# Recurrent and short-convolution mixing block with gated feed-forward, two sequence halves

A Trainium2 kernel in Tile, and a series of changes to it. Each change is traced through the code, then its result is given.

For each half of 1024 columns, `in_phase` runs twelve units (eight gated recurrences, four short convolutions) on products of split F32R weights, and `sweeps` then forms the output projection as seven block products whose operand sums are prepared in DRAM. `up_phase` and a second `sweeps` do the same for the gated feed-forward, and a final norm scales the result into `yT`. TensorE and nc.sync issue in the order of the code, while the other engines are scheduled by tracked dependences. Stores are queued with `defer` and issued by `tick`, which runs after each weight load (those of the first two products of the first half excepted), so a store's count of ticks fixes its place among the loads on nc.sync. Pages come from tags with fixed slots (28 "act", 7 "tmp", 10 "w", 2 "wr"), and a slot is free again once the last access of its tile is done.

## The inputs

The reference program's inputs, by name, type and shape:

~~~text
x: float32 [1, 2048, 1024]
norm1_g: float32 [1, 1024]
w_in: float32 [1, 1024, 3584]
lru_conv_w: float32 [1, 4, 1024]
lru_conv_b: float32 [1, 1024]
lru_wa: float32 [1, 16, 64, 64]
lru_ba: float32 [1, 1024]
lru_wx: float32 [1, 16, 64, 64]
lru_bx: float32 [1, 1024]
lru_lambda: float32 [1, 1024]
sc_conv_w: float32 [1, 3, 512]
w_out: float32 [1, 1536, 1024]
norm2_g: float32 [1, 1024]
w_up: float32 [1, 1024, 6144]
ffn_conv_w: float32 [1, 3, 6144]
w_down: float32 [1, 3072, 1024]
final_g: float32 [1024]
~~~

## The kernel

This version passes the check below.

~~~python
from contextlib import ExitStack
import concourse.bass as bass
import concourse.tile as tile
from concourse import mybir
from concourse._compat import with_exitstack
F32 = mybir.dt.float32
F32R = mybir.dt.float32r
AF = mybir.ActivationFunctionType
ALU = mybir.AluOpType
P = 128
D = 1024
S = 2048
KC = D // P
T = 1024
NB = 512
NH = S // T
NLRU = 8
NSC = 4
NFF = 24
UNITS = [(u[0], int(u[1])) for u in "L0 L1 S0 L2 L3 S1 L4 L5 S2 L6 L7 S3".split()]
EPS = 1e-6
HP = 120
HW = 90
WARM = 11
NOUT = NLRU + NSC
NI = NFF // 2
NO = NOUT // 2
W_OPS = ["W21", "W11", "W22", "W12"]
S_OPS = ["S1", "S2", "S3", "S4"]
F_OPS = ["B11", "B21", "B22", "T1", "T2", "T3", "T4"]
SWEEPS = [
    ("W11", "B11", True),
    ("S1", "T1", False),
    ("S2", "T2", True),
    ("W12", "B21", False),
    ("S3", "T3", True),
    ("S4", "B22", False),
    ("W22", "T4", True),
]
TAKEN = [
    [("11", 1, False)],
    [("12", 1, False), ("22", -1, False)],
    [("12", 1, False)],
    [("11", 1, True)],
    [("22", -1, True)],
    [("12", 1, True)],
    [("21", -1, True)],
]
PLACE = {"11": (0, 0), "12": (0, 1), "21": (1, 0), "22": (1, 1)}
O_G1, O_G2, O_GF = 0, 8, 16
O_LCW = 24
O_LCB = O_LCW + 32
O_BA = O_LCB + 8
O_BX = O_BA + 8
O_LAM = O_BX + 8
O_SCW = O_LAM + 8
O_FCW = O_SCW + 12
NPAR = O_FCW + 144
@with_exitstack
def block_kernel(
    ctx: ExitStack,
    tc: tile.TileContext,
    xT: bass.AP,
    w_in: bass.AP,
    w_gate: bass.AP,
    w_out: bass.AP,
    w_up: bass.AP,
    w_down: bass.AP,
    par: bass.AP,
    yT: bass.AP,
):
    nc = tc.nc
    ctx.enter_context(tc.manual_schedule(engines={mybir.EngineType.PE, mybir.EngineType.SP}))
    cp = ctx.enter_context(tc.tile_pool(name="cp", bufs=1))
    sb = ctx.enter_context(tc.tile_pool(name="sb", bufs=1))
    ub = ctx.enter_context(tc.tile_pool(name="ub", bufs=1))
    dr = ctx.enter_context(tc.tile_pool(name="dr", bufs=1, space=bass.MemoryType.DRAM))
    pp = ctx.enter_context(tc.tile_pool(name="pp", bufs=8, space=bass.MemoryType.PSUM))
    prm = cp.tile([P, NPAR], F32, name="prm")
    nc.sync.dma_start(prm, par)
    ones = cp.tile([P, P], F32, name="ones")
    nc.gpsimd.memset(ones, 1.0 / D)
    ones_r = cp.tile([P, P], F32R, name="ones_r")
    nc.scalar.activation(ones_r, ones, AF.Copy)
    eps = cp.tile([P, 1], F32, name="eps")
    nc.gpsimd.memset(eps, EPS)
    c8 = cp.tile([P, NLRU], F32, name="c8")
    nc8 = cp.tile([P, NLRU], F32, name="nc8")
    xl_halo = cp.tile([P, NLRU, 3], F32, name="xl_halo")
    h_last = cp.tile([P, NLRU], F32, name="h_last")
    p_halo = cp.tile([P, NSC, 2], F32, name="p_halo")
    u_halo = cp.tile([P, 2 * NFF, 2], F32, name="u_halo")
    def blocks(name, ops, n):
        return {o: [dr.tile([P, 2, NB], F32, name=f"{name}_{o}_{k}") for k in range(n // 2)] for o in ops}
    y_d = [blocks(f"y_d{h}", F_OPS, NO) for h in range(NH)]
    f_d = [blocks(f"f_d{h}", F_OPS, NI) for h in range(NH)]
    so_d = blocks("so_d", S_OPS, NO)
    sd_d = blocks("sd_d", S_OPS, NI)
    x2_d = [[dr.tile([2, P, T], F32, name=f"x2_d{h}_{m}") for m in range(KC // 2)] for h in range(NH)]
    x3_d = [dr.tile([2, P, T], F32, name=f"x3_d{m}") for m in range(KC // 2)]
    def col(o):
        return prm[:, o : o + 1]
    def page(name, tag, bufs):
        return sb.tile([P, 2, NB], F32, name=name, tag=tag, bufs=bufs)
    def act(name):
        return page(name, "act", 28)
    def wpage(name):
        return page(name, "w", 10)
    def tmp(name):
        return page(name, "tmp", 7)
    def big(name, side):
        return ub.tile([P, T + 3], F32, name=name, tag="ab"[side], bufs=2)
    def raw_tile(name):
        return sb.tile([P, 6, NB], F32, name=name, tag="wr", bufs=2)
    def pst(name):
        return pp.tile([P, NB], F32, name=name, tag="ps")
    def pst2(name):
        return [pst(f"{name}_b{b}") for b in range(T // NB)]
    def flat(t):
        return t.rearrange("p a b -> p (a b)")
    def r32(ap):
        return ap.bitcast(F32R)
    def blk(b):
        return slice(b * NB, (b + 1) * NB)
    def decay_rates():
        z = cp.tile([P, NLRU], F32, name="dz")
        t = cp.tile([P, NLRU], F32, name="dt")
        e = cp.tile([P, NLRU], F32, name="de")
        s2 = cp.tile([P, NLRU], F32, name="ds2")
        lam = prm[:, O_LAM : O_LAM + NLRU]
        nc.vector.tensor_scalar(z, lam, -1.0, None, ALU.mult)
        nc.vector.tensor_tensor(z, z, lam, ALU.max)
        nc.scalar.activation(t, z, AF.Tanh, scale=1.0 / 16.0)
        nc.vector.tensor_scalar(e, t, 1.0, None, ALU.add)
        nc.vector.reciprocal(e, e)
        nc.vector.tensor_scalar(t, t, -1.0, 1.0, ALU.mult, ALU.add)
        nc.vector.tensor_tensor(e, e, t, ALU.mult)
        for _ in range(3):
            nc.vector.tensor_tensor(e, e, e, ALU.mult)
        nc.vector.tensor_scalar(t, e, 2.0, None, ALU.add)
        nc.vector.reciprocal(t, t)
        nc.vector.tensor_tensor(t, t, e, ALU.mult)
        nc.vector.tensor_tensor(s2, t, t, ALU.mult)
        nc.vector.tensor_scalar(e, s2, 1.0 / 21.0, None, ALU.mult)
        for k in range(9, 0, -1):
            nc.vector.scalar_tensor_tensor(e, e, 1.0 / (2 * k + 1), s2, ALU.add, ALU.mult)
        nc.vector.scalar_tensor_tensor(e, e, 1.0, t, ALU.add, ALU.mult)
        nc.vector.tensor_scalar(t, lam, -1.0, 0.0, ALU.mult, ALU.max)
        nc.vector.scalar_tensor_tensor(t, e, 2.0, t, ALU.mult, ALU.add)
        nc.vector.tensor_scalar(c8, t, 8.0, None, ALU.mult)
        nc.vector.tensor_scalar(nc8, t, -8.0, None, ALU.mult)
    waiting = []
    def defer(n, dst, src):
        waiting.append([n, dst, src])
    def tick():
        for w in waiting:
            w[0] -= 1
        due = [w for w in waiting if w[0] <= 0]
        waiting[:] = [w for w in waiting if w[0] > 0]
        for _, dst, src in due:
            nc.sync.dma_start(dst, src)
    def split(hi, lo, src):
        nc.scalar.activation(r32(hi), src, AF.Copy)
        nc.vector.tensor_tensor(r32(lo), src, hi, ALU.subtract)
    def mm3(ps, w, x, first, last):
        (whi, wlo), (xhi, xlo) = w, x
        for i, (a, b) in enumerate(((whi, xhi), (whi, xlo), (wlo, xhi))):
            nc.tensor.matmul(ps, r32(a), r32(b), start=(first and i == 0), stop=(last and i == 2))
    gate_raw = {}
    def load_parts(src, name, parts, gate=None):
        tile_ = raw_tile(f"wr_{name}")
        raw = flat(tile_)
        hi = flat(wpage(f"wh_{name}"))
        lo = flat(wpage(f"wl_{name}"))
        n = T // parts
        for i in range(parts):
            ks = slice(i * n, (i + 1) * n)
            nc.sync.dma_start(raw[:, ks], src[:, ks])
            with tc.high_priority(offset=HW):
                split(hi[:, ks], lo[:, ks], raw[:, ks])
            if gate is not None and i == 0:
                gate_raw[gate] = tile_[:, 4, : 2 * P]
                nc.sync.dma_start(gate_raw[gate], w_gate[gate])
            yield hi, lo
    def load_weights(src, name, gate=None):
        out = next(load_parts(src, name, 1, gate))
        tick()
        return out
    def wcol(hl, k):
        s = slice(k * P, (k + 1) * P)
        return hl[0][:, s], hl[1][:, s]
    def product_step(ps, w, x, first, last):
        (whi, wlo), (xhi, xlo) = w, x
        for i, (a, b) in enumerate(((whi, xhi), (whi, xlo), (wlo, xhi))):
            for t in range(T // NB):
                nc.tensor.matmul(
                    ps[t], r32(a), r32(b[:, blk(t)]), start=(first and i == 0), stop=(last and i == 2)
                )
    def product(ps, wts, acts):
        n = len(acts)
        for k in range(n):
            product_step(ps, wcol(wts, k), acts[k], k == 0, k == n - 1)
    def add_square(acc, src, first, name, eng):
        if first:
            nc.scalar.activation(acc, src, AF.Square)
        else:
            sq = flat(tmp(f"sq_{name}"))[:, : src.shape[-1]]
            nc.scalar.activation(sq, src, AF.Square)
            eng.tensor_tensor(acc, acc, sq, ALU.add)
    def mean_split(acc, name):
        n = acc.shape[-1]
        hi = flat(tmp(f"rh_{name}"))[:, :n]
        lo = flat(tmp(f"rl_{name}"))[:, :n]
        with tc.high_priority(offset=HP):
            split(hi, lo, acc)
        return hi, lo
    def inv_rms(acc, name, parts=None):
        n = acc.shape[-1]
        terms = parts or mean_split(acc, name)
        pss = [pst(f"ms_{name}_{t}") for t in range(0, n, NB)]
        for i, x in enumerate(terms):
            for b, p in enumerate(pss):
                nc.tensor.matmul(p, ones_r, r32(x[:, blk(b)]), start=i == 0, stop=i == len(terms) - 1)
        with tc.high_priority(offset=HP):
            y = flat(tmp(f"ry_{name}"))[:, :n]
            for b, p in enumerate(pss):
                nc.scalar.activation(y[:, blk(b)], p, AF.Abs_reciprocal_sqrt, bias=eps)
                nc.vector.scalar_tensor_tensor(acc[:, blk(b)], p, EPS, y[:, blk(b)], ALU.add, ALU.mult)
            nc.vector.scalar_tensor_tensor(acc, acc, -0.5, y, ALU.mult, ALU.mult)
            nc.vector.scalar_tensor_tensor(acc, acc, 1.5, y, ALU.add, ALU.mult)
        return acc
    def with_halo(name, n, half, store, side):
        t = big(name, side)
        if half == 0:
            nc.gpsimd.memset(t[:, 0:n], 0.0)
        else:
            nc.gpsimd.tensor_copy(t[:, 0:n], store)
        return t
    def keep_halo(t, n, half, store):
        if half < NH - 1:
            nc.gpsimd.tensor_copy(store, t[:, T : T + n])
    def conv(dst, src, taps, o_w, bias=None):
        last = taps - 1
        if bias is None:
            nc.scalar.activation(dst, src[:, last : last + T], AF.Copy, scale=col(o_w + last))
        else:
            nc.scalar.activation(dst, src[:, last : last + T], AF.Identity, scale=col(o_w + last), bias=bias)
        for k in range(last - 1, -1, -1):
            nc.vector.scalar_tensor_tensor(dst, src[:, k : k + T], col(o_w + k), dst, ALU.mult, ALU.add)
    def lru_conv(c, half, ps, rs):
        xl = with_halo(f"xl{half}_{c}", 3, half, xl_halo[:, c, :], c % 2)
        evac(xl[:, 3 : 3 + T], ps, rs)
        keep_halo(xl, 3, half, xl_halo[:, c, :])
        cv = flat(act(f"cv{half}_{c}"))
        conv(cv, xl, 4, O_LCW + 4 * c, bias=col(O_LCB + c))
        xc = (flat(act(f"xch{half}_{c}")), flat(act(f"xcl{half}_{c}")))
        split(xc[0], xc[1], cv)
        return xc, cv
    def lru_gate(c, half, ps, rs):
        g = flat(act(f"g{half}_{c}"))
        evac(g, ps, rs)
        return g
    def gate_weights(c, half):
        raw = gate_raw[c]
        gw = flat(act(f"gw{half}_{c}"))
        hi, lo = gw[:, 0 : 2 * P], gw[:, 2 * P : 4 * P]
        with tc.high_priority(offset=HW):
            split(hi, lo, raw)
        return hi, lo
    def lru_gates(c, half, xc, gw):
        pss = []
        for g, name in enumerate("ri"):
            ps = pst2(f"z{name}{half}_{c}")
            product_step(ps, wcol(gw, g), xc, True, True)
            pss.append(ps)
        return pss
    def lru_scan(c, half, cv, g, ps_r, ps_i):
        n = f"{half}_{c}"
        r, i, a = (flat(act(f"{x}{n}")) for x in "ria")
        with tc.high_priority(offset=HP):
            for dst, ps, o in ((r, ps_r, O_BA), (i, ps_i, O_BX)):
                for b, p in enumerate(ps):
                    nc.scalar.activation(dst[:, blk(b)], p, AF.Sigmoid, bias=col(o + c))
        nc.vector.tensor_tensor(i, i, cv, ALU.mult)
        m = cv
        nc.scalar.activation(a, r, AF.Exp, scale=nc8[:, c : c + 1])
        nc.scalar.activation(m, r, AF.Tanh, scale=c8[:, c : c + 1])
        nc.scalar.activation(r, a, AF.Square)
        nc.vector.scalar_tensor_tensor(m, r, 1.0, m, ALU.add, ALU.mult)
        nc.scalar.activation(m, m, AF.Sqrt)
        nc.vector.tensor_tensor(i, i, m, ALU.mult)
        h = r
        init = 0.0 if half == 0 else h_last[:, c : c + 1]
        nc.vector.tensor_tensor_scan(h, a, i, init, ALU.mult, ALU.add)
        if half < NH - 1:
            nc.gpsimd.tensor_copy(h_last[:, c : c + 1], h[:, T - 1 : T])
        nc.scalar.activation(g, g, AF.Gelu_apprx_tanh)
        nc.vector.tensor_tensor(h, g, h, ALU.mult)
        return h
    def in_product(o, half, acts):
        ps = pst2(f"zin{half}_{o}")
        product(ps, load_weights(w_in[o], f"in{half}_{o}", o - NLRU if NLRU <= o < 2 * NLRU else None), acts)
        return ps
    def evac(dst, ps, rs):
        with tc.high_priority(offset=HP):
            for b, p in enumerate(ps):
                nc.vector.tensor_tensor(dst[:, blk(b)], p, rs[:, blk(b)], ALU.mult)
    def sc_first(s, half, acts, rs, ps):
        cc = flat(act(f"cc{half}_{s}"))
        evac(cc, ps, rs)
        ps = in_product(24 + s, half, acts)
        pr = with_halo(f"pr{half}_{s}", 2, half, p_halo[:, s, :], 0)
        evac(pr[:, 2 : 2 + T], ps, rs)
        nc.vector.tensor_tensor(pr[:, 2 : 2 + T], pr[:, 2 : 2 + T], cc, ALU.mult)
        keep_halo(pr, 2, half, p_halo[:, s, :])
        return pr
    def sc_second(s, half, acts, rs, pr):
        ps = in_product(16 + s, half, acts)
        sbt = flat(act(f"sb{half}_{s}"))
        evac(sbt, ps, rs)
        cv = flat(act(f"sv{half}_{s}"))
        conv(cv, pr, 3, O_SCW + 3 * s)
        nc.vector.tensor_tensor(cv, cv, sbt, ALU.mult)
        return cv
    def x_prep(half, k, parts=1):
        x = (flat(act(f"x{half}_{k}")) if half == 0 else big(f"x{half}_{k}", k % 2))[:, :T]
        hi = flat(act(f"xh{half}_{k}"))
        lo = flat(act(f"xl{half}_{k}"))
        g = col(O_G1 + k)
        n = T // parts
        for i in range(parts):
            ts = slice(i * n, (i + 1) * n)
            nc.sync.dma_start(x[:, ts], xT[k, :, half * T + i * n : half * T + (i + 1) * n])
            nc.scalar.activation(r32(hi[:, ts]), x[:, ts], AF.Copy, scale=g)
            nc.vector.scalar_tensor_tensor(r32(lo[:, ts]), x[:, ts], g, hi[:, ts], ALU.mult, ALU.subtract)
        return hi, lo, x
    def x_square(half, k, acc, x):
        add_square(acc, x, k == 0, f"a{half}_{k}", nc.vector)
    def first_product(unit):
        kind, c = unit
        return c if kind == "L" else 20 + c
    def in_phase(half, acts, acc, between):
        if half == 0:
            acts = []
            loads = [load_parts(w_in[o], f"in{half}_{o}", KC // 2, g) for o, g in ((0, None), (NLRU, 0))]
            wts = [None, None]
            pss = [pst2(f"zin{half}_{o}") for o in (0, NLRU)]
            xs = []
            for k in range(KC):
                for i, ld in enumerate(loads):
                    wts[i] = next(ld, wts[i])
                hi, lo, x = x_prep(half, k, 2 if k == 0 else 1)
                acts.append((hi, lo))
                xs.append(x)
                for ps, wt in zip(pss, wts):
                    product_step(ps, wcol(wt, k), acts[k], k == 0, k == KC - 1)
            for k in range(KC):
                x_square(half, k, acc, xs[k])
        else:
            pss = [in_product(o, half, acts) for o in (0, NLRU)]
        parts = mean_split(acc, f"a{half}")
        gw = gate_weights(0, half)
        ps_2 = in_product(1, half, acts) if half == 0 else None
        rs = inv_rms(acc, f"a{half}", parts)
        xc, cv = lru_conv(0, half, pss[0], rs)
        if half == 0:
            decay_rates()
        cur = (xc, cv, lru_gate(0, half, pss[1], rs))
        ps_n = None
        for n, (kind, c) in enumerate(UNITS):
            nxt = UNITS[n + 1] if n + 1 < len(UNITS) else None
            if kind == "L":
                if len(cur) < 3:
                    cur = (*cur, lru_gate(c, half, in_product(NLRU + c, half, acts), rs))
                xc, cv, g = cur
                ps_n = ps_2 or in_product(first_product(nxt), half, acts)
                ps_2 = None
                ps_g = in_product(NLRU + nxt[1], half, acts) if n == 0 else None
                if n > 0:
                    gw = gate_weights(c, half)
                gates = lru_gates(c, half, xc, gw)
                if nxt[0] == "L":
                    cur = lru_conv(nxt[1], half, ps_n, rs)
                    if ps_g is not None:
                        cur = (*cur, lru_gate(nxt[1], half, ps_g, rs))
                y = lru_scan(c, half, cv, g, *gates)
            else:
                pr = sc_first(c, half, acts, rs, ps_n)
                y = sc_second(c, half, acts, rs, pr)
                if nxt is not None:
                    ps_n = in_product(first_product(nxt), half, acts)
                    cur = lru_conv(nxt[1], half, ps_n, rs)
            if n % 2 == 0:
                put(y_d[half], 4, n // 2, "B11", y[:, blk(0)])
                even = y
            else:
                c, d = flat(tmp(f"yc{half}_{n}")), flat(tmp(f"yd{half}_{n}"))
                combine(y_d[half], 4, n // 2, even, y, c, d)
            between(n)
    def put(dst, when, i, op, src):
        defer(when, dst[op][i // 2][:, i % 2, :], src)
    def combine(dst, when, i, a, b, c, d):
        t0, t1 = blk(0), blk(1)
        nc.vector.tensor_tensor(c[:, t0], a[:, t0], a[:, t1], ALU.subtract)
        nc.vector.tensor_tensor(d[:, t0], b[:, t1], a[:, t1], ALU.subtract)
        nc.vector.scalar_tensor_tensor(c[:, t1], c[:, t0], -1.0, b[:, t1], ALU.mult, ALU.subtract)
        nc.vector.scalar_tensor_tensor(d[:, t1], c[:, t1], -1.0, b[:, t0], ALU.mult, ALU.subtract)
        for op, src in zip(
            ("T1", "T2", "B21", "T3", "B22", "T4"), (c[:, t0], c[:, t1], b[:, t0], d[:, t0], b[:, t1], d[:, t1])
        ):
            put(dst, when, i, op, src)
    def add_squares(acc, t, i, r, name):
        a = acc[:, blk(t)]
        sq = tmp(f"sq_{name}_{t}_{i}")
        nc.scalar.activation(flat(sq), flat(r), AF.Square)
        if i == 0:
            nc.vector.tensor_tensor(a, sq[:, 0, :], sq[:, 1, :], ALU.add)
        else:
            nc.vector.tensor_tensor(a, a, sq[:, 0, :], ALU.add)
            nc.vector.tensor_tensor(a, a, sq[:, 1, :], ALU.add)
    def res_page(name, side):
        return ub.tile([P, 2, NB], F32, name=name, tag="ab"[side], bufs=2)
    def x_residual(half, alloc):
        def get(key, p):
            mh, t = PLACE[key]
            r = alloc(key, f"xr{half}_{key}_{p}")
            c = 4 * mh + 2 * p
            o = half * T + t * NB
            nc.sync.dma_start(r, xT[c : c + 2, :, o : o + NB].rearrange("m p c -> p m c"))
            return r
        return get
    def store_pair(dst, t, r, when=1):
        defer(when, dst[:, :, blk(t)].rearrange("m p c -> p m c"), r)
    def h_prep(half, k, rs):
        a = big(f"ha{half}_{k}", 0)[:, :T]
        b = big(f"hb{half}_{k}", 0)[:, :T]
        for t, kk in ((a, k), (b, k + 4)):
            nc.sync.dma_start(t, x2_d[half][kk // 2][kk % 2])
            nc.vector.scalar_tensor_tensor(t, t, col(O_G2 + kk), rs, ALU.mult, ALU.mult)
        c = flat(tmp(f"hc{half}_{k}"))
        q = flat(tmp(f"hq{half}_{k}"))[:, :NB]
        t0, t1 = blk(0), blk(1)
        nc.vector.tensor_tensor(c[:, t0], a[:, t0], a[:, t1], ALU.subtract)
        nc.vector.scalar_tensor_tensor(c[:, t1], c[:, t0], -1.0, b[:, t1], ALU.mult, ALU.subtract)
        nc.vector.tensor_tensor(a[:, t1], b[:, t1], a[:, t1], ALU.subtract)
        nc.vector.scalar_tensor_tensor(q, c[:, t1], -1.0, b[:, t0], ALU.mult, ALU.subtract)
        out = {}
        for t, names in ((a, ("B11", "T3")), (b, ("B21", "B22")), (c, ("T1", "T2"))):
            hi, lo = act(f"hh{names[0]}{half}_{k}"), act(f"hl{names[0]}{half}_{k}")
            split(flat(hi), flat(lo), t)
            for i, n in enumerate(names):
                out[n] = (hi[:, i, :], lo[:, i, :])
        t4 = act(f"ht{half}_{k}")
        split(t4[:, 0, :], t4[:, 1, :], q)
        out["T4"] = (t4[:, 0, :], t4[:, 1, :])
        return out
    def up_weights(half, j):
        n = f"up{half}_{j}"
        raw = raw_tile(f"wr_{n}")
        for dst, ch in ((raw[:, 1:4:2, :], j), (raw[:, 0:3:2, :], NFF + j)):
            nc.sync.dma_start(dst, w_up[ch].rearrange("p (h c) -> p h c", h=2))
        tick()
        def two(lo_i, hi_i, name):
            src = raw[:, lo_i : hi_i + 1 : hi_i - lo_i, :]
            hi, lo = wpage(f"wh{name}_{n}"), wpage(f"wl{name}_{n}")
            split(hi, lo, src)
            return [(hi[:, i, :], lo[:, i, :]) for i in range(2)]
        def add(o, a, b):
            nc.vector.tensor_tensor(raw[:, o, :], raw[:, a, :], raw[:, b, :], ALU.add)
        add(4, 2, 0)
        w11, s1 = two(1, 4, "a")
        add(5, 4, 1)
        w12, s2 = two(3, 5, "b")
        add(1, 1, 0)
        s3, w22 = two(1, 2, "c")
        add(0, 5, 3)
        d = wpage(f"whd_{n}")
        split(d[:, 0, :], d[:, 1, :], raw[:, 0, :])
        return {"W11": w11, "W12": w12, "W22": w22, "S1": s1, "S2": s2, "S3": s3, "S4": (d[:, 0, :], d[:, 1, :])}
    class Pair:
        def __init__(self, half, j, hs, wt):
            self.half, self.j, self.hs, self.wt = half, j, hs, wt
            self.x, self.a, self.c = None, None, None
        def run(self, ps, w, x, first, last):
            hi, lo = self.wt[w]
            for k in range(4):
                s = slice(k * P, (k + 1) * P)
                f, l = first and k == 0, last and k == 3
                for i, (p, o) in enumerate(((hi, 0), (hi, 1), (lo, 0))):
                    nc.tensor.matmul(
                        ps,
                        r32(p[:, s]),
                        r32(self.hs[k][x][o]),
                        start=f and i == 0,
                        stop=l and i == 2,
                        skip_group_check=True,
                    )
        def copy(self, dst):
            with tc.high_priority(offset=HP):
                nc.scalar.activation(dst, self.x, AF.Copy)
        def add(self, dst, ps):
            with tc.high_priority(offset=HP):
                nc.vector.tensor_tensor(dst, ps, dst, ALU.add)
        def begin(self):
            n = f"{self.half}_{self.j}"
            self.ug = with_halo(f"ug{n}", 2, self.half, u_halo[:, self.j, :], 0)
            self.un = with_halo(f"un{n}", 2, self.half, u_halo[:, NFF + self.j, :], 1)
            self.g = [self.ug[:, 2 + b * NB : 2 + (b + 1) * NB] for b in range(2)]
            self.n = [self.un[:, 2 + b * NB : 2 + (b + 1) * NB] for b in range(2)]
            self.x = pst(f"zx{n}")
            self.run(self.x, "W11", "B11", True, False)
            self.copy(self.g[0])
        def sum1(self):
            self.c = pst(f"zc{self.half}_{self.j}")
            self.run(self.c, "S1", "T1", True, False)
        def second(self):
            a = pst(f"za{self.half}_{self.j}")
            self.run(a, "W12", "B21", True, True)
            self.add(self.g[0], a)
        def middle(self, between):
            self.run(self.x, "S2", "T2", False, False)
            self.copy(self.g[1])
            between()
            self.run(self.x, "S3", "T3", False, False)
            self.copy(self.n[1])
            self.add(self.n[1], self.c)
        def fourth(self):
            self.run(self.x, "W22", "T4", False, True)
            self.copy(self.n[0])
            keep_halo(self.un, 2, self.half, u_halo[:, NFF + self.j, :])
        def end(self):
            self.run(self.c, "S4", "B22", False, True)
            self.add(self.g[1], self.c)
            keep_halo(self.ug, 2, self.half, u_halo[:, self.j, :])
    even = []
    def up_rest(half, j, ug, un):
        cg, cu = flat(tmp(f"cg{half}_{j}")), flat(tmp(f"cu{half}_{j}"))
        conv(cu, un, 3, O_FCW + 3 * (NFF + j))
        conv(cg, ug, 3, O_FCW + 3 * j)
        nc.scalar.activation(cg, cg, AF.Gelu_apprx_tanh)
        nc.vector.scalar_tensor_tensor(cu, cg, -1.0, cu, ALU.mult, ALU.mult)
        when = {NFF - 2: 3, NFF - 1: 6}.get(j, 1)
        if j % 2 == 0:
            put(f_d[half], when, j // 2, "B11", cu[:, blk(0)])
            even.append(cu)
        else:
            combine(f_d[half], when, j // 2, even.pop(), cu, cg, flat(tmp(f"tt{half}_{j}")))
    def up_phase(half, hs, between):
        wts = [up_weights(half, 0), up_weights(half, 1)]
        cur = Pair(half, 0, hs, wts[0])
        cur.begin()
        cur.sum1()
        for j in range(NFF):
            if j + 2 < NFF:
                wts.append(up_weights(half, j + 2))
            nxt = Pair(half, j + 1, hs, wts[j + 1]) if j + 1 < NFF else None
            if nxt is None:
                cur.middle(cur.sum1)
                cur.second()
                cur.fourth()
            else:
                cur.middle(cur.second)
                nxt.begin()
                cur.fourth()
                if j + 2 < NFF:
                    nxt.sum1()
            cur.end()
            up_rest(half, j, cur.ug, cur.un)
            cur = nxt
            between(j)
    def sums(src, dst, i):
        a, b, c = tmp(f"sa{i}"), tmp(f"sb{i}"), tmp(f"sc{i}")
        for o, t in zip(W_OPS, (a[:, 0, :], a[:, 1, :], b[:, 0, :], b[:, 1, :])):
            nc.sync.dma_start(t, src[W_OPS.index(o), i // 2].rearrange("p (k c) -> p k c", k=2)[:, i % 2, :])
        add = nc.vector.tensor_tensor
        add(c[:, 0, :], a[:, 0, :], b[:, 0, :], ALU.add)
        add(c[:, 1, :], c[:, 0, :], a[:, 1, :], ALU.add)
        add(a[:, 0, :], a[:, 0, :], a[:, 1, :], ALU.add)
        add(b[:, 1, :], c[:, 1, :], b[:, 1, :], ALU.add)
        for o, t in zip(S_OPS, (c[:, 0, :], c[:, 1, :], a[:, 0, :], b[:, 1, :])):
            put(dst, 2, i, o, t)
    def sums_at(at, also=None):
        def between(n):
            if also is not None:
                also(n)
            if n in at:
                sums(*at[n])
        return between
    def sweeps(half, wsrc, fsrc, ni, name, residual, done, beside, tail=0):
        keep = None
        res = {}
        step = 0
        for s, (wo, fo, on_x) in enumerate(SWEEPS):
            if s == 0:
                xs = [pst(f"{name}x{half}_{m}") for m in range(4)]
            ps = xs if on_x else [pst(f"{name}y{half}_{s}_{m}") for m in range(4)]
            first, last = s == 0 or not on_x, s == len(SWEEPS) - 1
            held = []
            def mm(ms, wt, ft, i, k):
                for m in ms:
                    c = slice(m * P, (m + 1) * P)
                    w = (wt[0][:, k, c], wt[1][:, k, c])
                    for n, (p, x) in enumerate(((w[0], ft[0]), (w[0], ft[1]), (w[1], ft[0]))):
                        nc.tensor.matmul(
                            ps[m],
                            r32(p),
                            r32(x[:, k, :]),
                            start=first and i == 0 and n == 0,
                            stop=(last or not on_x) and i == ni - 1 and n == 2,
                            skip_group_check=True,
                        )
            for i2 in range(ni // 2):
                raw = raw_tile(f"wr_{name}{half}_{s}_{i2}")
                nc.sync.dma_start(raw[:, 0:2, :], wsrc(wo, i2))
                nc.sync.dma_start(raw[:, 2:4, :], fsrc[fo][i2])
                tick()
                parts = []
                with tc.high_priority(offset=HW):
                    for o, n in ((0, "w"), (2, "f")):
                        hi, lo = wpage(f"{n}h_{name}{half}_{s}_{i2}"), wpage(f"{n}l_{name}{half}_{s}_{i2}")
                        split(hi, lo, raw[:, o : o + 2, :])
                        parts.append((hi, lo))
                if i2 == 1:
                    for key, _, _ in TAKEN[s]:
                        if key not in res:
                            res[key] = [residual(key, p) for p in range(2)]
                for k in range(2):
                    if last and 2 * i2 + k >= ni - tail:
                        held.append((*parts, 2 * i2 + k, k))
                    else:
                        mm(range(4), *parts, 2 * i2 + k, k)
                beside(step)
                step += 1
            for m in range(4):
                for h in held:
                    mm((m,), *h)
                for key, sign, final in TAKEN[s]:
                    r = res[key][m // 2][:, m % 2, :]
                    with tc.high_priority(offset=HP):
                        nc.vector.tensor_tensor(r, r, ps[m], ALU.add if sign > 0 else ALU.subtract)
                    if final:
                        done(key, m, res[key][m // 2])
    def nothing(_):
        pass
    warm = pst("warm")
    for i in range(WARM):
        nc.tensor.matmul(warm[:, :P], ones, ones, start=True, stop=True)
    def acc_tile(name):
        return flat(tmp(f"ss_{name}"))
    ss1 = [None, None]
    ss2 = [None, None]
    ss1[0] = acc_tile("a0")
    in_phase(0, None, ss1[0], sums_at({n: (w_out, so_d, n - 2) if n < 2 + NO else (w_down, sd_d, n - 2 - NO) for n in range(2, 11)}))
    x1 = []
    ss1[1] = acc_tile("a1")
    ss2[0] = acc_tile("b0")
    def x1_beside(s):
        if s % 2 == 0 and 2 <= s <= 2 * KC:
            hi, lo, x = x_prep(1, len(x1))
            x_square(1, len(x1), ss1[1], x)
            x1.append((hi, lo))
    def wsrc(w, sums):
        def get(o, i2):
            if o in W_OPS:
                return w[W_OPS.index(o), i2].rearrange("p (k c) -> p k c", k=2)
            return sums[o][i2]
        return get
    def store_done(dst, acc, name):
        def done(key, m, r):
            if m % 2 == 0:
                return
            mh, t = PLACE[key]
            store_pair(dst[2 * mh + m // 2], t, r, 2 if key == "21" else 4)
            add_squares(acc, t, 0 if key in ("11", "22") and m == 1 else 1, r, f"{name}{key}{m}")
        return done
    out_w = wsrc(w_out, so_d)
    sweeps(
        0,
        out_w,
        y_d[0],
        NO,
        "o",
        x_residual(0, lambda key, n: act(n)),
        store_done(x2_d[0], ss2[0], "b0"),
        x1_beside,
    )
    rs2 = [[], []]
    def late_mean(acc, name, out, first):
        held = []
        def between(n):
            if n == first:
                held.append(mean_split(acc, name))
            elif n == first + 1:
                out.append(inv_rms(acc, name, held[0]))
        return between
    in_phase(
        1,
        x1,
        ss1[1],
        sums_at({n: (w_down, sd_d, n + 1) for n in range(2, 11)}, late_mean(ss2[0], "b0", rs2[0], 1)),
    )
    hs = [[], []]
    ss2[1] = acc_tile("b1")
    def h_beside(half, at):
        def beside(s):
            if s in at:
                hs[half].append(h_prep(half, len(hs[half]), rs2[half][0]))
        return beside
    def res_alloc(key, n):
        return res_page(n, 1) if key == "12" else tmp(n) if key == "21" else act(n)
    sweeps(
        1,
        out_w,
        y_d[1],
        NO,
        "o",
        x_residual(1, res_alloc),
        store_done(x2_d[1], ss2[1], "b1"),
        h_beside(0, (2, 6, 10, 15)),
    )
    up_phase(0, hs[0], late_mean(ss2[1], "b1", rs2[1], 1))
    ss3 = acc_tile("c0")
    down_w = wsrc(w_down, sd_d)
    def down_residual(half, alloc):
        def get(key, p):
            mh, t = PLACE[key]
            r = alloc(key, f"x2r{half}_{key}_{p}")
            nc.sync.dma_start(r, x2_d[half][2 * mh + p][:, :, blk(t)].rearrange("m p c -> p m c"))
            return r
        return get
    sweeps(
        0,
        down_w,
        f_d[0],
        NI,
        "d",
        down_residual(0, lambda key, n: res_page(n, "21 12".split().index(key)) if key in ("21", "12") else act(n)),
        store_done(x3_d, ss3, "c0"),
        h_beside(1, (4, 12, 25, 34)),
    )
    rs3 = []
    up_phase(1, hs[1], late_mean(ss3, "c0", rs3, 1))
    def scaled(ap, m, rs):
        nc.vector.scalar_tensor_tensor(ap, ap, col(O_GF + m), rs, ALU.mult, ALU.mult)
    accl = [flat(tmp(f"ss_l{t}"))[:, :NB] for t in range(2)]
    kept = {}
    terms = []
    def down1_beside(s):
        if s >= 4 and s % 4 == 0 and s // 4 <= KC // 2:
            i = s // 4 - 1
            for m in range(2):
                t = act(f"fx{i}_{m}")
                nc.sync.dma_start(flat(t), x3_d[i][m])
                scaled(flat(t), 2 * i + m, rs3[0])
                defer(1, yT[2 * i + m, :, 0:T], flat(t))
        if s == 6 * (NI // 2) + 1:
            finish_block(1, inv_rms(accl[1], "l1"))
    def finish_block(t, rs):
        for key in ("12", "22") if t else ("11", "21"):
            mh = PLACE[key][0]
            for p, r in enumerate(kept[key]):
                for m in range(2):
                    scaled(r[:, m, :], 4 * mh + 2 * p + m, rs)
                c = 4 * mh + 2 * p
                o = T + t * NB
                defer(4, yT[c : c + 2, :, o : o + NB].rearrange("m p c -> p m c"), r)
    def down1_done(key, m, r):
        t = PLACE[key][1]
        if m % 2 == 0:
            kept.setdefault(key, []).append(r)
        with tc.high_priority(offset=HP if key == "21" else 0):
            if key == "21" and m == 3:
                sq = flat(tmp("sq_last"))[:, :NB]
                nc.scalar.activation(sq, r[:, 1, :], AF.Square)
                terms.extend(mean_split(sq, "l2"))
                return
            add_square(accl[t], r[:, m % 2, :], key in ("11", "22") and m == 0, f"l{key}_{m}", nc.vector)
            if key == "21" and m == 2:
                terms.extend(mean_split(accl[0], "l0"))
    sweeps(1, down_w, f_d[1], NI, "d", down_residual(1, lambda key, n: act(n)), down1_done, down1_beside, tail=4)
    finish_block(0, inv_rms(accl[0], "l0", terms))
    while waiting:
        tick()
def _cols(a):
    import numpy as np
    a = np.asarray(a)
    return a.reshape(-1, P).T
def _taps(a):
    import numpy as np
    a = np.asarray(a)
    k, c = a.shape
    return a.reshape(k, c // P, P).transpose(2, 1, 0).reshape(P, -1)
def _blocks(w, n):
    import numpy as np
    w = w.reshape(n // 2, 2, 2, P, 2, NB)
    at = ((1, 0), (0, 0), (1, 1), (0, 1))
    return np.stack([w[:, :, kh, :, mh].transpose(0, 2, 1, 3).reshape(n // 2, P, T) for mh, kh in at])
def _arrange(i):
    import numpy as np
    f = {k: np.asarray(v) for k, v in i.items()}
    x = f["x"]
    out = {}
    out["xT"] = x[0].T.reshape(KC, P, S)
    out["w_in"] = f["w_in"][0].reshape(KC, P, 28, P).transpose(2, 1, 0, 3).reshape(28, P, D)
    wg = np.zeros((NLRU, P, 2, P), x.dtype)
    for g, name in enumerate(("lru_wa", "lru_wx")):
        w = f[name][0].reshape(NLRU, 2, 64, 64)
        wg[:, 0:64, g, 0:64] = w[:, 0]
        wg[:, 64:128, g, 64:128] = w[:, 1]
    out["w_gate"] = wg.reshape(NLRU, P, 2 * P)
    w = f["w_out"][0].reshape(NOUT, P, D)
    out["w_out"] = _blocks(w[[c if kind == "L" else NLRU + c for kind, c in UNITS]], NO)
    out["w_down"] = _blocks(f["w_down"][0], NI)
    out["w_up"] = f["w_up"][0].reshape(KC, P, 2 * NFF, P).transpose(2, 1, 0, 3).reshape(2 * NFF, P, D)
    out["par"] = np.concatenate(
        [
            _cols(f["norm1_g"][0]),
            _cols(f["norm2_g"][0]),
            _cols(f["final_g"]),
            _taps(f["lru_conv_w"][0]),
            _cols(f["lru_conv_b"][0]),
            _cols(f["lru_ba"][0]),
            _cols(f["lru_bx"][0]),
            _cols(f["lru_lambda"][0]),
            _taps(f["sc_conv_w"][0]),
            _taps(f["ffn_conv_w"][0]),
        ],
        axis=1,
    )
    return {k: np.ascontiguousarray(v) for k, v in out.items()}
_INS = ["xT", "w_in", "w_gate", "w_out", "w_up", "w_down", "par"]
def kernel(**inputs):
    import numpy as np
    import concourse.bacc as bacc
    from concourse.bass_utils import run_bass_kernel_spmd
    nc = bacc.Bacc("TRN2", target_bir_lowering=False, num_devices=1, dynamic_dma_scratch_size=1024)
    arranged = _arrange(inputs)
    arrays, args = {}, []
    for name in _INS:
        a = arranged[name]
        arrays[f"in_{name}"] = a
        args.append(nc.dram_tensor(f"in_{name}", a.shape, mybir.dt.from_np(a.dtype), kind="ExternalInput").ap())
    args.append(nc.dram_tensor("out_yT", (KC, P, S), F32, kind="ExternalOutput").ap())
    with tile.TileContext(nc) as tc:
        block_kernel(tc, *args)
    r = run_bass_kernel_spmd(nc, [arrays], core_ids=[0])
    y = r.results[0]["out_yT"]
    return np.ascontiguousarray(y.reshape(D, S).T).reshape(1, S, D)
~~~

## The check

Each version is built for the chip and then run in the instruction-level simulator with its race detector on. The run must end, and the outputs must be finite and agree with the reference within bounds. A version can fail by a data race (a PSUM bank conflict among them), a semaphore race, a deadlock, NaN or inf, wrong values, a read of memory that it has not written, or a refusal by the build. The simulator fills memory that was never written with NaN and refuses most reads of bytes that still belong to an earlier tile. Tile gives a tile its slot at its first write; tiles of one tag take their slots in the order in which the code first writes them, while other ready work may be reordered; a deadlock over slots is found when the kernel is built.

## Change 1, to the kernel above

~~~diff
--- before.py
+++ after.py
@@ -391,7 +391,7 @@
                     ps_n = in_product(first_product(nxt), half, acts)
                     cur = lru_conv(nxt[1], half, ps_n, rs)
             if n % 2 == 0:
-                put(y_d[half], 4, n // 2, "B11", y[:, blk(0)])
+                put(y_d[half], 5 if n < NOUT - 2 else 4, n // 2, "B11", y[:, blk(0)])
                 even = y
             else:
                 c, d = flat(tmp(f"yc{half}_{n}")), flat(tmp(f"yd{half}_{n}"))
@@ -568,23 +568,19 @@
             up_rest(half, j, cur.ug, cur.un)
             cur = nxt
             between(j)
-    def sums(src, dst, i):
-        a, b, c = tmp(f"sa{i}"), tmp(f"sb{i}"), tmp(f"sc{i}")
-        for o, t in zip(W_OPS, (a[:, 0, :], a[:, 1, :], b[:, 0, :], b[:, 1, :])):
-            nc.sync.dma_start(t, src[W_OPS.index(o), i // 2].rearrange("p (k c) -> p k c", k=2)[:, i % 2, :])
-        add = nc.vector.tensor_tensor
-        add(c[:, 0, :], a[:, 0, :], b[:, 0, :], ALU.add)
-        add(c[:, 1, :], c[:, 0, :], a[:, 1, :], ALU.add)
-        add(a[:, 0, :], a[:, 0, :], a[:, 1, :], ALU.add)
-        add(b[:, 1, :], c[:, 1, :], b[:, 1, :], ALU.add)
-        for o, t in zip(S_OPS, (c[:, 0, :], c[:, 1, :], a[:, 0, :], b[:, 1, :])):
-            put(dst, 2, i, o, t)
-    def sums_at(at, also=None):
+    SUMS = (("S1", "W21", "W22"), ("S3", "W21", "W11"), ("S2", "S1", "W11"), ("S4", "S2", "W12"))
+    def sums_at(stages, also=None):
         def between(n):
             if also is not None:
                 also(n)
-            if n in at:
-                sums(*at[n])
+            for k, src, dst, i2 in stages.get(n, ()):
+                o, a, b = SUMS[k // 2]
+                t = dst[o][i2]
+                if k % 2 == 0:
+                    old = src[W_OPS.index(a), i2] if a in W_OPS else flat(dst[a][i2])
+                    nc.scalar.dma_start(flat(t), old)
+                else:
+                    nc.gpsimd.dma_start(flat(t), src[W_OPS.index(b), i2], accum_op=ALU.add, max_dma_last_dim=2 * T)
         return between
     def sweeps(half, wsrc, fsrc, ni, name, residual, done, beside, tail=0):
         keep = None
@@ -650,7 +646,10 @@
     ss1 = [None, None]
     ss2 = [None, None]
     ss1[0] = acc_tile("a0")
-    in_phase(0, None, ss1[0], sums_at({n: (w_out, so_d, n - 2) if n < 2 + NO else (w_down, sd_d, n - 2 - NO) for n in range(2, 11)}))
+    out_sums = {}
+    for k in range(8):
+        out_sums[k + 1] = [(k, w_out, so_d, i2) for i2 in range(NO // 2)]
+    in_phase(0, None, ss1[0], sums_at(out_sums))
     x1 = []
     ss1[1] = acc_tile("a1")
     ss2[0] = acc_tile("b0")
@@ -697,7 +696,7 @@
         1,
         x1,
         ss1[1],
-        sums_at({n: (w_down, sd_d, n + 1) for n in range(2, 11)}, late_mean(ss2[0], "b0", rs2[0], 1)),
+        sums_at({k + 3: [(k, w_down, sd_d, i2) for i2 in range(NI // 2)] for k in range(8)}, late_mean(ss2[0], "b0", rs2[0], 1)),
     )
     hs = [[], []]
     ss2[1] = acc_tile("b1")
~~~

The sums in so_d and sd_d, formed on VectorE in tmp tiles, become staged DRAM copies and accumulating DMAs, and most B11 stores wait five ticks. Two things are to be checked: whether each accumulate into dst[o][i2] is ordered after the copy that fills it and before any read of its sum, and whether each later B11 store frees its "act" slot before nc.sync needs that slot's successor.

`t = dst[o][i2]` is named twice: an even k copies into it from nc.scalar, and one unit later the odd k adds into it from nc.gpsimd. Both touch one `dr` tile, so the tracked dependence makes the add wait for the copy's completion. The Trainium skill's page "DMA: Bandwidth & Descriptors" asks exactly this of an accumulate. S2 copies S1 at k = 4, after k = 1, and S4 copies S2 at k = 6, after k = 5. The last adds stand at unit 8 of the first half for so_d and unit 10 of the second for sd_d, and every load of a sum in `sweeps` follows its last add. Each block is therefore read complete.

The activations hold 16 of 28 "act" pages. After unit 0, which needs 12 pages with no y before it, units 3, 6 and 9 are the fullest: cv, xch, xcl, g, gw, the next cv, xch, xcl and r, i, a make 11, with one earlier y not yet issued. That is 12 of 12, so no page waits on a later store. Unit 10 keeps four ticks: two in unit 11, then i2 = 0 and i2 = 1 of the first sweep. Its block is loaded at i2 = 2.

Verdict: it passes the check.

Result: the version passed the check.

## Change 2, on top of change 1

~~~diff
--- before.py
+++ after.py
@@ -391,7 +391,7 @@
                     ps_n = in_product(first_product(nxt), half, acts)
                     cur = lru_conv(nxt[1], half, ps_n, rs)
             if n % 2 == 0:
-                put(y_d[half], 5 if n < NOUT - 2 else 4, n // 2, "B11", y[:, blk(0)])
+                put(y_d[half], 4, n // 2, "B11", y[:, blk(0)])
                 even = y
             else:
                 c, d = flat(tmp(f"yc{half}_{n}")), flat(tmp(f"yd{half}_{n}"))
~~~

The deferral of every B11 store in in_phase becomes four ticks, where all but the last had five. Two things are to be checked: whether each B11 store's new place among the nc.sync weight loads leaves no circular wait over the "act" and "wr" slots, and whether every B11 block of y_d is stored before the first sweep loads it.

`load_weights` ticks after its load, and from unit 1 on the units make 1, 3, 2, 2, 3, 2, 2, 3, 2, 2 and 2 loads. Four ticks place the B11 stores of units 0, 2, 4, 6 and 8 in units 2, 4, 6, 8 and 10. All the weights a y needs are loaded ahead of its store. A "wr" slot that carries gate weights is freed when `gate_weights` fills gw, an "act" page, and at most one load stands between. Beside 16 activation pages, units 3, 6 and 9 need 11 pages and one earlier y, which is 12 of the 12 left. No gw page waits on a store that stands later on nc.sync, so no circle closes.

B11 block i2 holds units 4 * i2 and 4 * i2 + 2. The last store, of unit 10, counts two ticks in unit 11. The third follows the sweep's loads at i2 = 0 and the fourth those at i2 = 1. `B11` block 2 is loaded at i2 = 2, after that store in the code, and the tracked dependence makes it wait.

Verdict: it passes the check.

Result: the version passed the check.

## Change 3, to the kernel above

~~~diff
--- before.py
+++ after.py
@@ -395,7 +395,7 @@
                 even = y
             else:
                 c, d = flat(tmp(f"yc{half}_{n}")), flat(tmp(f"yd{half}_{n}"))
-                combine(y_d[half], 4, n // 2, even, y, c, d)
+                combine(y_d[half], 5, n // 2, even, y, c, d)
             between(n)
     def put(dst, when, i, op, src):
         defer(when, dst[op][i // 2][:, i % 2, :], src)
~~~

The stores that combine defers in in_phase wait five ticks instead of four, while sums still uses "tmp" tiles. Two things are to be checked: whether the stores of yc and yd release their "tmp" slots before nc.sync reaches a load in sums that needs them, and whether the last T1 block of y_d is stored before sweeps loads it.

In the second `in_phase`, `combine` at unit 5 writes `yc1_5` and `yd1_5`, whose stores wait five ticks. Units 6 and 7 load weights twice each, so at `between(7)` four ticks have passed and one is missing. Unit 7 has by then written `yc1_7` and `yd1_7`. With `ss_a1` and `ss_b0`, six of seven "tmp" slots are held. The pages of the call at unit 6 went out on the two ticks of unit 7.

`between(7)` calls `sums` with i = 8. Its first two loads fill `sa8`, the seventh slot, and its third writes `sb8`, which needs an eighth. nc.sync issues in code order. The fifth tick comes after unit 8's first weight load, behind this load. The load waits for the stores of unit 5, and those stores stand behind the load, so the circle is closed. In the first half `ss_b0` is not yet live and both loaded pages fit.

The `T1` place holds: the fifth tick after unit 11 is i2 = 1 of sweep 1, before block 2 is loaded.

Verdict: it deadlocks.

Result: the version deadlocked.

~~~text
DeadlockException: Deadlock detected!
Tile pr1_3_5822 (needed by I-5823, InstTensorCopy from kernel.py::237) is waiting for a slot of tag 'a' of pool 'ub' (bufs=2); all of that tag's slots are held by pr1_2_5249, xl1_6_5379.
Tile sb8_5174 (needed by I-5178, InstDMACopy from kernel.py::574) is waiting for a slot of tag 'tmp' of pool 'sb' (bufs=7); all of that tag's slots are held by sa8_5173, ss_a1_2689, ss_b0_2690, yc1_5_4813, yc1_7_5167, yd1_5_4814, yd1_7_5168.
If the tiles on a line above must be live at the same time, raise bufs= for their tag or give some of them another tag.
  line 844, in kernel: with tile.TileContext(nc) as tc:
~~~

## Change 4, to the kernel above

~~~diff
--- before.py
+++ after.py
@@ -155,9 +155,8 @@
     def tick():
         for w in waiting:
             w[0] -= 1
-        due = [w for w in waiting if w[0] <= 0]
-        waiting[:] = [w for w in waiting if w[0] > 0]
-        for _, dst, src in due:
+        while waiting and waiting[0][0] <= 0:
+            _, dst, src = waiting.pop(0)
             nc.sync.dma_start(dst, src)
     def split(hi, lo, src):
         nc.scalar.activation(r32(hi), src, AF.Copy)
@@ -578,13 +577,14 @@
         add(a[:, 0, :], a[:, 0, :], a[:, 1, :], ALU.add)
         add(b[:, 1, :], c[:, 1, :], b[:, 1, :], ALU.add)
         for o, t in zip(S_OPS, (c[:, 0, :], c[:, 1, :], a[:, 0, :], b[:, 1, :])):
-            put(dst, 2, i, o, t)
-    def sums_at(at, also=None):
+            put(dst, 3, i, o, t)
+    def sums_at(src, dst, at, also=None):
         def between(n):
             if also is not None:
                 also(n)
-            if n in at:
-                sums(*at[n])
+            for i, m in enumerate(at):
+                if m == n:
+                    sums(src, dst, i)
         return between
     def sweeps(half, wsrc, fsrc, ni, name, residual, done, beside, tail=0):
         keep = None
@@ -650,7 +650,7 @@
     ss1 = [None, None]
     ss2 = [None, None]
     ss1[0] = acc_tile("a0")
-    in_phase(0, None, ss1[0], sums_at({n: (w_out, so_d, n - 2) if n < 2 + NO else (w_down, sd_d, n - 2 - NO) for n in range(2, 11)}))
+    in_phase(0, None, ss1[0], sums_at(w_out, so_d, range(2, 2 + NO)))
     x1 = []
     ss1[1] = acc_tile("a1")
     ss2[0] = acc_tile("b0")
@@ -697,7 +697,7 @@
         1,
         x1,
         ss1[1],
-        sums_at({n: (w_down, sd_d, n + 1) for n in range(2, 11)}, late_mean(ss2[0], "b0", rs2[0], 1)),
+        sums_at(w_down, sd_d, (0, 1, 2, 2, 3, 4, 5, 5, 6, 7, 8, 8), late_mean(ss2[0], "b0", rs2[0], 1)),
     )
     hs = [[], []]
     ss2[1] = acc_tile("b1")
~~~

tick now issues deferred stores strictly in queue order, stores from sums wait three ticks, and all w_down sums move to the second in_phase, sometimes two per unit. Two things are to be checked: whether the seven "tmp" slots suffice where combine and two sums calls meet, and whether a store held behind the head of waiting still precedes every load of its y_d, f_d or x2_d block.

In the first `in_phase`, `sums` runs with i = 0 at unit 2 and i = 1 at unit 3. After unit 2, behind the `combine` stores of unit 1, which go out on the next tick, `waiting` holds that unit's B11 store with four ticks and, behind it, four stores from `sums` with three. Unit 3 ticks twice, leaving two and one, so nothing of i = 0 is issued. "tmp" then holds `sa0`, `sb0`, `sc0`, `ss_a0`, `yc0_3` and `yd0_3`. The first two loads of i = 1 fill `sa1`, the seventh slot, and the next needs `sb1`. The next tick follows unit 4's first weight load, behind this load on nc.sync, and the B11 head would hold the stores one tick longer still. The load waits for stores that stand behind it.

The order of stores does hold. Unit 10's B11 goes out at i2 = 1, before block 2 is loaded. The three-tick B11 of j = 22 stands ahead of the six-tick stores of j = 23, and x2_d is read a phase later. Two calls at unit 2 of the second `in_phase` also overfill "tmp", but that phase comes later.

Verdict: it deadlocks.

Result: the version deadlocked.

~~~text
DeadlockException: Deadlock detected!
Tile pr0_2_2027 (needed by I-2028, InstMemset from kernel.py::234) is waiting for a slot of tag 'a' of pool 'ub' (bufs=2); all of that tag's slots are held by pr0_1_1438, xl0_4_1574.
Tile sb1_1200 (needed by I-1204, InstDMACopy from kernel.py::573) is waiting for a slot of tag 'tmp' of pool 'sb' (bufs=7); all of that tag's slots are held by sa0_1009, sa1_1199, sb0_1010, sc0_1011, ss_a0_271, yc0_3_1193, yd0_3_1194.
If the tiles on a line above must be live at the same time, raise bufs= for their tag or give some of them another tag.
  line 844, in kernel: with tile.TileContext(nc) as tc:
~~~

## Change 5, to the kernel above

~~~diff
--- before.py
+++ after.py
@@ -578,13 +578,14 @@
         add(a[:, 0, :], a[:, 0, :], a[:, 1, :], ALU.add)
         add(b[:, 1, :], c[:, 1, :], b[:, 1, :], ALU.add)
         for o, t in zip(S_OPS, (c[:, 0, :], c[:, 1, :], a[:, 0, :], b[:, 1, :])):
-            put(dst, 2, i, o, t)
-    def sums_at(at, also=None):
+            put(dst, 3, i, o, t)
+    def sums_at(src, dst, at, also=None):
         def between(n):
             if also is not None:
                 also(n)
-            if n in at:
-                sums(*at[n])
+            for i, m in enumerate(at):
+                if m == n:
+                    sums(src, dst, i)
         return between
     def sweeps(half, wsrc, fsrc, ni, name, residual, done, beside, tail=0):
         keep = None
@@ -650,7 +651,7 @@
     ss1 = [None, None]
     ss2 = [None, None]
     ss1[0] = acc_tile("a0")
-    in_phase(0, None, ss1[0], sums_at({n: (w_out, so_d, n - 2) if n < 2 + NO else (w_down, sd_d, n - 2 - NO) for n in range(2, 11)}))
+    in_phase(0, None, ss1[0], sums_at(w_out, so_d, range(2, 2 + NO)))
     x1 = []
     ss1[1] = acc_tile("a1")
     ss2[0] = acc_tile("b0")
@@ -697,7 +698,7 @@
         1,
         x1,
         ss1[1],
-        sums_at({n: (w_down, sd_d, n + 1) for n in range(2, 11)}, late_mean(ss2[0], "b0", rs2[0], 1)),
+        sums_at(w_down, sd_d, (0, 1, 2, 2, 3, 4, 5, 5, 6, 7, 8, 8), late_mean(ss2[0], "b0", rs2[0], 1)),
     )
     hs = [[], []]
     ss2[1] = acc_tile("b1")
~~~

The w_down sums all move to the second in_phase, with two sums calls after some units, and stores from sums wait three ticks instead of two. Two things are to be checked: whether the twelve calls fill every sd_d block before the down sweeps load it, and whether the seven "tmp" slots let the second call's loads proceed on nc.sync ahead of the still deferred stores.

`(0, 1, 2, 2, 3, 4, 5, 5, 6, 7, 8, 8)` has twelve entries, so i runs from 0 to 11. `put` writes half `i % 2` of block `i // 2`, which fills the six blocks of each sum. The last calls come at unit 8, units 9 to 11 tick six more times, and the down sweeps follow a phase later. This place holds.

In the first `in_phase`, `range(2, 2 + NO)` calls `sums` with i = 0 at unit 2 and i = 1 at unit 3. Unit 3 loads weights twice, so the three-tick stores of i = 0 lack one tick, and `sa0`, `sb0` and `sc0` stay held. `ss_a0`, `yc0_3` and `yd0_3` make six of seven "tmp" slots. `sa1` takes the seventh, and the third load of i = 1 needs `sb1`. The third tick follows unit 4's first weight load, which stands behind this load on nc.sync. The load waits for the stores and the stores for the load.

Unit 2 of the second `in_phase` is a second fault: `ss_a1`, `ss_b0`, `yc1_1`, `yd1_1` and two calls need ten slots. The first half comes earlier.

Verdict: it deadlocks.

Result: the version deadlocked.

~~~text
DeadlockException: Deadlock detected!
Tile pr0_2_2031 (needed by I-2032, InstMemset from kernel.py::235) is waiting for a slot of tag 'a' of pool 'ub' (bufs=2); all of that tag's slots are held by pr0_1_1442, xl0_4_1578.
Tile sb1_1200 (needed by I-1204, InstDMACopy from kernel.py::574) is waiting for a slot of tag 'tmp' of pool 'sb' (bufs=7); all of that tag's slots are held by sa0_1009, sa1_1199, sb0_1010, sc0_1011, ss_a0_271, yc0_3_1193, yd0_3_1194.
If the tiles on a line above must be live at the same time, raise bufs= for their tag or give some of them another tag.
  line 845, in kernel: with tile.TileContext(nc) as tc:
~~~
